# A change to a kernel

A Trainium2 kernel in raw Bass. Each change is traced through the code before it is run; then its result is given, and at the end why.

## The inputs

From the reference program:

~~~python
D_MODEL = 1024
BATCH = 1
SEQ = 256
DEPTH = 2
GRID_W = 64
CTX_LEN = 256
N_MIXERS = 4
Q_BLOCK = 128
CHUNK = 64
ROPE_THETA = 10000.0
NORM_EPS = 1e-6
N_MOD = 9
D_FF = 2816
DIFF_HEADS = 8
DIFF_HEAD_DIM = D_MODEL // DIFF_HEADS // 2
RET_HEADS = 4
RET_KEY_DIM = D_MODEL // RET_HEADS
RET_VAL_DIM = 2 * D_MODEL // RET_HEADS
HGRN_EXPAND = 128
HGRN_HEADS = D_MODEL // HGRN_EXPAND
HGRN_KEY_DIM = HGRN_EXPAND
HGRN_VAL_DIM = D_MODEL // HGRN_HEADS
GQA_HEAD_DIM = 128
GQA_Q_HEADS = D_MODEL // GQA_HEAD_DIM
GQA_KV_HEADS = 2
GQA_GROUP = GQA_Q_HEADS // GQA_KV_HEADS
kernel_name = "hybrid_interleaved_diffusion_trunk"
_drawn_inputs = setup_inputs
def setup_inputs(seed: int = 0) -> dict:
    key = jax.random.key(seed)
    ks = jax.random.split(key, 32)
    D, F = D_MODEL, D_FF
    cnt = [len(range(m, DEPTH, N_MIXERS)) for m in range(N_MIXERS)]
    nA, nB, nC, nD = cnt
    def nrm(i, shape, scale):
        return jax.random.normal(ks[i], shape, jnp.float32) * scale
    gqa_in = D + 2 * GQA_KV_HEADS * GQA_HEAD_DIM
    return {
        "x": nrm(0, (BATCH, SEQ, D), 1.0),
        "c": nrm(1, (BATCH, D), 1.0),
        "ctx": nrm(2, (BATCH, CTX_LEN, D), 1.0),
        "c_ctx": nrm(3, (D,), 1.0),
        "mod_w": nrm(4, (DEPTH, D, N_MOD * D), 0.5 * D ** -0.5),
        "mod_b": nrm(5, (DEPTH, N_MOD * D), 0.02),
        "ffn1_w13": nrm(6, (DEPTH, D, 2 * F), D ** -0.5),
        "ffn1_w2": nrm(7, (DEPTH, F, D), F ** -0.5),
        "ffn2_w13": nrm(8, (DEPTH, D, 2 * F), D ** -0.5),
        "ffn2_w2": nrm(9, (DEPTH, F, D), F ** -0.5),
        "diff_w_in": nrm(10, (nA, D, 3 * D), D ** -0.5),
        "diff_w_out": nrm(11, (nA, D, D), D ** -0.5),
        "diff_lambda": nrm(12, (nA, 4, DIFF_HEAD_DIM), 0.1),
        "diff_subln_g": 1.0 + nrm(13, (nA, 2 * DIFF_HEAD_DIM), 0.02),
        "ret_w_in": nrm(14, (nB, D, 6 * D), D ** -0.5),
        "ret_w_out": nrm(15, (nB, 2 * D, D), (2 * D) ** -0.5),
        "ret_decay_exp": 5.0 + jnp.arange(RET_HEADS, dtype=jnp.float32) + nrm(16, (nB, 2, RET_HEADS), 0.1),
        "hgrn_w_in": nrm(17, (nC, D, 5 * D), D ** -0.5),
        "hgrn_w_out": nrm(18, (nC, D, D), D ** -0.5),
        "hgrn_lb_logits": nrm(19, (DEPTH, D), 0.1),
        "hgrn_norm_g": 1.0 + nrm(20, (nC, HGRN_VAL_DIM), 0.02),
        "gqa_w_in": nrm(21, (nD, D, gqa_in), D ** -0.5),
        "gqa_w_out": nrm(22, (nD, D, D), D ** -0.5),
        "gqa_q_norm_g": 1.0 + nrm(23, (nD, GQA_HEAD_DIM), 0.02),
        "gqa_k_norm_g": 1.0 + nrm(24, (nD, GQA_HEAD_DIM), 0.02),
        "final_norm_g": 1.0 + nrm(25, (D,), 0.02),
    }
def setup_inputs(seed=0):
    import zlib
    import numpy as np
    out = dict(_drawn_inputs(seed))
    spreads = {}
    factors = {'diff_lambda': 3.766, 'diff_subln_g': 8.0, 'final_norm_g': 2.808}
    for name, (base, spread) in spreads.items():
        noise = np.random.default_rng([zlib.crc32(name.encode()), seed]).standard_normal(out[name].shape)
        drawn = base * np.exp(spread * noise) if base else spread * noise
        out[name] = __import__('jax').numpy.asarray(drawn.astype(out[name].dtype))
    for name, factor in factors.items():
        out[name] = (out[name] * factor).astype(out[name].dtype)
    return out
~~~

## The kernel

This version passes the check below. Parts that the changes do not touch are left out, as marked.

~~~python
from contextlib import ExitStack
import concourse.bass as bass
from concourse import mybir
import numpy as np
ALU = mybir.AluOpType
ACT = mybir.ActivationFunctionType
AX = mybir.AxisListType
F32 = mybir.dt.float32
F32R = mybir.dt.float32r
P = 128
D = 1024
DT = D // P
LAT = 256
CTX = 256
TOK = LAT + CTX
TT = TOK // P
F = 2816
FT = F // P
DEPTH = 2
N_MOD = 9
MODT = N_MOD * DT
EPS = 1e-6
GRID_W = 64
THETA = 10000.0
CW = 256
W2_ROWS = (6, 5, 6, 5)
UP_PAIRS = F // CW
DH = 8
DD = 64
LAM_INIT = 0.8 - 0.6 * float(np.exp(np.float64(0.0)))
# ... lines 31 to 40 stand in the diff
    t = np.arange(n_tokens, dtype=np.float32)
    row, col = np.floor(t / GRID_W).astype(np.float32), np.mod(t, GRID_W).astype(np.float32)
    inv = np.float32(THETA) ** (-np.arange(nq, dtype=np.float32) * np.float32(2.0) / np.float32(head_dim // 2))
    cos, sin = [], []
    for pos in (row, col):
# ... lines 46 to 60 left out
C_KEEP = 3 * P + LAT
C_DROPE = C_KEEP
C_RROPE = C_DROPE + 2 * LAT
# ... lines 64 to 83 stand in the diff
        else:
            add("ret_q", q=2, s=2)
            add("ret_k", q=2, s=2)
            add("ret_v", q=4, s=4)
            add("ret_attn")
            add("ret_gate", q=4, s=4, x=16)
# ... lines 90 to 98 stand in the diff
        return t[:, i, :]
    return t[:, bass.ds(i, 1), :].rearrange("p a b -> p (a b)")
def trunk(nc, x, c, ctx_in, c_ctx, mod_w, mod_b, f1_w13, f1_w2, f2_w13, f2_w2, diff_w_in, diff_w_out,
# ... lines 102 to 104 left out
    with ExitStack() as stack:
        def sb(name, shape, dt=F32, where=stack):
            return where.enter_context(nc.sbuf_tensor(name, shape, dt))
        def sem(name):
            return stack.enter_context(nc.semaphore(name))
        hT = sb("hT", [P, DT, TOK])
        xh = sb("xh", [P, DT, TOK], F32R)
# ... lines 112 to 115 left out
        tmp = sb("tmp", [P, 5, TOK])
        keep = sb("keep", [P, C_KEEP])
        ones = sb("ones", [P, P])
        modT = sb("modT", [P, DEPTH * MODT, 2])
        modb = sb("modb", [P, DEPTH * MODT])
        cond = sb("cond", [P, DT, 2])
        gcols = sb("gcols", [P, DT + 1])
        sc1 = sb("sc1", [P, DT, 2])
        gate = sb("gate", [P, DT, 2])
        small = sb("small", [P, 168])
# ... lines 126 to 133 stand in the diff
            uh = sb("uh", [P, FT, TOK], F32R, where=g)
            ul = sb("ul", [P, FT, TOK], F32R, where=g)
        with ExitStack() as g:
            oh = sb("oh", [P, 2 * D // P, LAT], F32R, where=g)
            ol = sb("ol", [P, 2 * D // P, LAT], F32R, where=g)
        region = sb("region", [P, 2 * FT * TOK])
        taken = [0]
        def part(*shape, at=None):
            a = taken[0] if at is None else at
            n = int(np.prod(shape))
            taken[0] = a + n
            assert taken[0] <= 2 * FT * TOK
            names = "abcd"[:len(shape)]
            flat = region[:, a:a + n]
            if len(shape) == 1:
                return flat
            return flat.rearrange(f"p ({' '.join(names)}) -> p {' '.join(names)}",
                                  **{k: v for k, v in zip(names[1:], shape[1:])})
        crows = part(P, at=0)
        brows = part(DEPTH, P)
# ... lines 154 to 163 stand in the diff
        ex = part(2, 2, TOK)
        aTd = part(2, TT, LAT)
        orawd = part(DH, TOK)
        droped = part(2, LAT)
        qr = part(DT, LAT, at=0)
        kr = part(DT, TOK)
        vr = part(TT, 2 * D)
        dec = part(2, TT, LAT)
# ... lines 172 to 187 left out
        pt = stack.enter_context(nc.psum_tensor("pt", [P, 8, TOK], F32))
        SUM, BC = 7, 6
# ... lines 190 to 193 left out
        first_tile_done = sem("first_tile_done")
        evac = [sem("evac0"), sem("evac1")]
        u_hi_done, u_ready = sem("u_hi_done"), sem("u_ready")
        x_ready = sem("x_ready")
        x_hi_done = sem("x_hi_done")
        normed, affine = sem("normed"), sem("affine")
        sq_ready, sq_added = sem("sq_ready"), sem("sq_added")
        sum_ready, var_ready, rstd_ready = sem("sum_ready"), sem("var_ready"), sem("rstd_ready")
# ... lines 202 to 209 stand in the diff
        lam_step, lam_exp = sem("lam_step"), sem("lam_exp")
        rope_landed, swapped, rope_terms, roped = (sem("rope_landed"), sem("swapped"), sem("rope_terms"),
                                                   sem("roped"))
        scored, topped, shifted, exped = sem("scored"), sem("topped"), sem("shifted"), sem("exped")
        share_step, mixed, probs_turned, probs_ready = (sem("share_step"), sem("mixed"), sem("probs_turned"),
                                                        sem("probs_ready"))
        pv_done, o_copied, o_squared, o_summed = sem("pv_done"), sem("o_copied"), sem("o_squared"), sem("o_summed")
        hvar_ready, hrstd_ready, hdiag_ready, hbcast_ready = (sem("hvar_ready"), sem("hrstd_ready"),
                                                              sem("hdiag_ready"), sem("hbcast_ready"))
        o_scaled, o_hi = sem("o_scaled"), sem("o_hi")
        g_step, g_act, expo_ready = sem("g_step"), sem("g_act"), sem("expo_ready")
        dec_sum, dec_exp, dec_done = sem("dec_sum"), sem("dec_exp"), sem("dec_done")
        rscored, rprobs, rpv, rcopied, rsquared, rsummed = (sem("rscored"), sem("rprobs"), sem("rpv"),
                                                            sem("rcopied"), sem("rsquared"), sem("rsummed"))
        rvar, rrstd, rdiag, rbcast, rscaled = sem("rvar"), sem("rrstd"), sem("rdiag"), sem("rbcast"), sem("rscaled")
        gated, gate_hi = sem("gated"), sem("gate_hi")
# ... lines 226 to 236 stand in the diff
            def load(n, slot, pair, src, rows=8, first=False):
                if not first:
                    sp.wait_ge(lo_ready, n - 1)
# ... lines 240 to 249 stand in the diff
            sp.dma_start(crows[3 * DT:3 * DT + 1, :], diff_subln_g).then_inc(rows_landed, 16)
            for L in range(DEPTH):
                sp.dma_start(brows[0:MODT, L, :], mod_b[L].rearrange("(m p) -> m p", p=P)).then_inc(rows_landed, 16)
            for n in range(2):
                sp.dma_start(xrows[:, n, :], x[0, n * P:(n + 1) * P, :]).then_inc(xrows_landed, 16)
# ... lines 255 to 262 stand in the diff
                    v = w13[ph["f"]][ph["L"]].rearrange("(k p) (a j c) -> a p k j c", p=P, a=2, c=CW)
                    def pair(i, first=False):
                        for s in range(2):
# ... lines 266 to 279 stand in the diff
                        "(k p) (j c) -> p k j c", p=P, c=CW)
                    nc_ = len(ph["rows"])
                    with sp.Fori(0, 2) as i:
                        for g in range(2):
                            k0 = 0
                            for e, rows in enumerate(ph["rows"]):
                                n = g * nc_ + e
                                load(2 * q0 + 2 * nc_ * i + n, n % 2, None, column(v[:, k0:k0 + rows], 2 * i + g), rows)
                                k0 += rows
                elif kind in ("diff_qk", "diff_v", "ret_q", "ret_k", "ret_v", "ret_gate"):
                    w, col0, count = {"diff_qk": (diff_w_in, 0, 4), "diff_v": (diff_w_in, 2 * D, 2),
# ... lines 291 to 299 left out
                    with sp.Fori(0, count) as i:
                        for s in range(2):
                            load(2 * (q0 + i) + s, s, None, column(v, 2 * i + s))
                elif kind == "final":
                    for n in range(2):
                        sp.wait_ge(y_copied, DT * (n + 1))
                        sp.dma_start(out[0, n * P:(n + 1) * P, :], yrows[:, n, :]).then_inc(stored, 16)
                    sp.wait_ge(stored, 32)
        @block.gpsimd
# ... lines 309 to 317 stand in the diff
            def power(n, T):
                pool.wait_ge(var_ready, n + 1)
                if n == 0:
# ... lines 321 to 323 left out
            clear(0)
            for d in range(DT):
                pool.wait_ge(sq_ready, d + 1)
                pool.wait_ge(sq_added, d + 1)
                add(d, d % 2, TOK)
            for ph in phases:
# ... lines 330 to 360 stand in the diff
                            pool.wait_ge(sq_added, 9 * n + 4 * i + b + 1)
                            add(None, b % 2, T)
                elif kind == "diff_attn":
                    pool.wait_ge(hvar_ready, 1)
                    nc.gpsimd.tensor_tensor(hrstd, hvar, nhalf.to_broadcast([P, DH * TT]), ALU.pow).then_inc(hrstd_ready, 1)
                elif kind == "ret_attn":
# ... lines 367 to 370 left out
        def _(act):
# ... lines 372 to 387 left out
            for d in range(DT):
                act.wait_ge(h_loaded, d + 1)
                if d >= 2:
                    act.wait_ge(sq_added, d)
                square(0, d, d % 2, d, TOK)
            for s in range(2):
                split(0, s, first=True)
            for ph in phases:
                kind, q0, s0, T = ph["kind"], ph["q"], ph["s"], ph.get("T")
# ... lines 397 to 403 stand in the diff
                            nc.scalar.activation(xh[:, k, b * LAT:(b + 1) * LAT], tmp[:, k % 2, b * LAT:(b + 1) * LAT],
                                                 ACT.Identity, bias=modT[:, m0 + k, b:b + 1],
                                                 scale=sc1[:, k, b:b + 1]).then_inc(x_hi_done, 1)
                elif kind == "up":
                    def pair(i):
                        for t in range(2):
                            tile_done(s0 + i, 0, t, 2 * (q0 + i))
                            nc.scalar.activation(tmp[:, t, 0:T], pt[:, t, 0:T], ACT.Silu).then_inc(evac[0], 1)
                        split(q0 + i + 1, 0)
                        for t in range(2):
                            act.wait_ge(evac[1], 2 * (s0 + i) + t + 1)
                            nc.scalar.copy(row(uh, 2 * i + t)[:, 0:T], tmp[:, 2 + t, 0:T]).then_inc(u_hi_done, 1)
                        split(q0 + i + 1, 1)
# ... lines 417 to 419 left out
                elif kind == "down":
                    nc_, n = len(ph["rows"]), ph["n"]
                    def two_tiles(i):
                        for g in range(2):
                            for e in range(nc_):
# ... lines 425 to 431 left out
                                pair = q0 + nc_ * i + c_ // 2 + 1
# ... lines 433 to 449 left out
                elif kind in ("diff_v", "ret_v"):
                    dst, count = (vd, 2) if kind == "diff_v" else (vr, 4)
# ... lines 452 to 493 left out
                elif kind == "ret_attn":
# ... lines 495 to 507 left out
                    for h in range(RH):
# ... lines 509 to 512 left out
                        for k in range(2):
                            nc.scalar.activation(dec[:, h % 2, 2 + k], gap, ACT.Exp, scale=lgam[:, h:h + 1],
                                                 bias=bias_f[:, 2 * h + k:2 * h + k + 1]).then_inc(dec_exp, 1)
                            nc.scalar.activation(tmp[:, 2 + h % 2, k * LAT:(k + 1) * LAT], gap, ACT.Exp,
                                                 scale=nlgam[:, RH + h:RH + h + 1],
                                                 bias=bias_b[:, 2 * h + k:2 * h + k + 1]).then_inc(dec_exp, 1)
# ... lines 519 to 535 left out
        def _(dve):
            def rest(chunk, s):
                dve.wait_ge(hi_ready, chunk + 1)
                nc.vector.tensor_tensor(wl[:, s], raw[:, s], wh[:, s].bitcast(F32), ALU.subtract).then_inc(lo_ready, 1)
            def tile_done(set_use, s, t, n):
                if t == 0:
# ... lines 542 to 557 stand in the diff
                                        ALU.mult).then_inc(cols_ready, 1)
            dve.wait_ge(turned, 2)
            nc.vector.tensor_copy(modb[:, 0:MODT], pt[:, 5, 0:MODT]).then_inc(unturned, 1)
            dve.wait_ge(turned, 3)
            nc.vector.tensor_copy(modb[:, MODT:2 * MODT], pt[:, 6, 0:MODT]).then_inc(unturned, 1)
            for d in range(DT):
                dve.wait_ge(turned, 4 + d)
                nc.vector.tensor_copy(hT[:, d, :], pt[:, d % 4, :]).then_inc(h_loaded, 1)
            dve.wait_ge(rows_landed, 16 * 8)
            nc.vector.tensor_tensor(lamp, lamr[:, 0:4:2, :], lamr[:, 1:4:2, :], ALU.mult).then_inc(lam_step, 1)
            dve.wait_ge(lam_step, 1)
# ... lines 569 to 576 stand in the diff
                kind, q0, s0, T = ph["kind"], ph["q"], ph["s"], ph.get("T")
                if kind in ("norm", "final"):
                    n, T = ph["n"], T or LAT
# ... lines 580 to 586 stand in the diff
                    dve.wait_ge(rstd_ready, n + 1)
                    for b in range(T // P):
                        nc.vector.tensor_scalar(diag[:, b * P:(b + 1) * P], ident, rstd[:, b:b + 1], None,
                                                ALU.mult).then_inc(diag_ready, 1)
# ... lines 591 to 602 left out
                    m0 = L * MODT + first * DT
# ... lines 604 to 609 left out
                    for k in range(DT):
# ... lines 611 to 613 left out
                        for b in range(halves):
                            cut = slice(b * LAT, (b + 1) * LAT)
                            nc.vector.tensor_scalar(tmp[:, 2 + k % 2, cut], tmp[:, k % 2, cut], sc1[:, k, b:b + 1],
                                                    modT[:, m0 + k, b:b + 1], ALU.mult, ALU.add).then_inc(affine, 1)
                        dve.wait_ge(affine, ph["xh"] + halves * (k + 1))
                        dve.wait_ge(x_hi_done, ph["xh"] + halves * (k + 1))
                        nc.vector.tensor_tensor(xl[:, k, 0:T], tmp[:, 2 + k % 2, 0:T], xh[:, k, 0:T].bitcast(F32),
                                                ALU.subtract).then_inc(x_ready, 1)
# ... lines 622 to 661 stand in the diff
                elif kind == "down":
                    nc_ = len(ph["rows"])
                    dve.wait_ge(cols_ready, 2 * ph["n"])
                    def two_tiles(i):
                        for g in range(2):
                            for e in range(nc_):
                                c_ = g * nc_ + e
                                chunk = 2 * q0 + 2 * nc_ * i + c_
                                if e == nc_ - 1:
                                    for t in range(2):
                                        tile_done(s0 + i, g, t, chunk)
                                        d = 4 * i + 2 * g + t
                                        for b in range(T // LAT):
                                            cut = slice(b * LAT, (b + 1) * LAT)
                                            ins = nc.vector.scalar_tensor_tensor(
                                                row(hT, d)[:, cut], pt[:, 2 * g + t, cut], row(gate, d)[:, b:b + 1],
                                                row(hT, d)[:, cut], ALU.mult, ALU.add)
                                        ins.then_inc(evac[g], 1)
                                if isinstance(chunk, int) and chunk + 2 >= 2 * pairs_total:
                                    continue
                                rest(chunk + 2, c_ % 2)
                    if q0 + 2 * nc_ == pairs_total:
                        for i in range(2):
                            two_tiles(i)
# ... lines 686 to 693 stand in the diff
                    diff = kind == "diff_v"
                    per, count, base = (4, 2, 0) if diff else (2, 4, 16)
                    cos_sin = (lambda t: (droped[:, 0], droped[:, 1])) if diff else (lambda t: (rroped[:, 0, t % 2], rroped[:, 1, t % 2]))
                    def rope(r, bank, tile, table):
                        cos, sin = table
                        dve.wait_ge(swapped, r + 1)
                        nc.vector.tensor_tensor(tmp[:, bank % 2, 0:LAT], pt[:, bank, 0:LAT], sin, ALU.mult).then_inc(rope_terms, 1)
                        nc.vector.tensor_tensor(tile, tile, cos, ALU.mult).then_inc(rope_terms, 1)
# ... lines 702 to 865 left out
        def _(pe):
            state = dict()
            def products(s, nk, hi, lo, T, start, stop, order, marks):
                def one(t, k):
                    a, b = start and k == 0, stop and k == nk - 1
                    cut = slice(t * P, (t + 1) * P)
                    bank = pt[:, s_bank + t, 0:T]
                    nc.tensor.matmul(bank, wh[:, s, k, cut], hi(k), start=a, stop=False)
                    nc.tensor.matmul(bank, wh[:, s, k, cut], lo(k), start=False, stop=False)
                    return nc.tensor.matmul(bank, wl[:, s, k, cut], hi(k), start=False, stop=b)
                s_bank = state["bank"]
                if order == "row":
                    for k in range(nk):
                        marks(k)
                        a = one(0, k)
                        b = one(1, k)
                else:
                    for k in range(nk):
                        a = one(0, k)
                    if stop:
                        a.then_inc(first_tile_done, 1)
                        marks(0)
                    for k in range(nk):
                        b = one(1, k)
                if stop and order == "row":
                    a.then_inc(first_tile_done, 1)
                b.then_inc(chunk_done, 1)
            def claim(s, set_use):
# ... lines 894 to 937 stand in the diff
            pe.wait_ge(keep_landed, 16)
            pe.wait_ge(rows_landed, 16 * 8)
            turn(pt[:, 4, 0:3 * DT + 1], crows[0:3 * DT + 1, :]).then_inc(turned, 1)
            for L in range(DEPTH):
                turn(pt[:, 5 + L, 0:MODT], brows[0:MODT, L, :]).then_inc(turned, 1)
            pe.wait_ge(xrows_landed, 16 * TT)
            for d in range(DT):
                if d >= 4:
                    pe.wait_ge(h_loaded, d - 3)
                for n in range(TT):
                    ins = turn(pt[:, d % 4, n * P:(n + 1) * P], xrows[:, n, d * P:(d + 1) * P])
# ... lines 949 to 957 stand in the diff
                if kind in ("norm", "final"):
                    n, T = ph["n"], T or LAT
                    pe.wait_ge(sq_added, 9 * (n + 1))
                    for b in range(T // P):
                        ins = nc.tensor.matmul(pt[:, SUM, b:b + 1], ssq[:, b * P:(b + 1) * P], ones[:, 0:1], start=True, stop=True)
                    ins.then_inc(sum_ready, 1)
                    pe.wait_ge(diag_ready, ph["dg"] + T // P)
                    nc.tensor.matmul(pt[:, BC, 0:T], ones[:], diag[:, 0:T], start=True, stop=True).then_inc(bcast_ready, 1)
                    if kind == "final":
                        for b in range(2):
                            for d in range(DT):
                                e = DT * b + d
                                pe.wait_ge(y_done, d + 1)
                                if e >= 4:
                                    pe.wait_ge(y_copied, e - 3)
# ... lines 973 to 992 stand in the diff
                    def natural_pair(i, first):
                        for s in range(2):
                            pe.wait_ge(lo_ready, 2 * (q0 + i) + s + 1)
                            claim(s, s0 + i)
                            for n in range(TT):
                                at = pt[:, 2 * s + n // 2, (n % 2) * CW:(n % 2 + 1) * CW]
                                cut = slice(n * P, (n + 1) * P)
                                for k in range(DT):
                                    nc.tensor.matmul(at, xh[:, k, cut], wh[:, s, k, :], start=(k == 0), stop=False)
                                    nc.tensor.matmul(at, xh[:, k, cut], wl[:, s, k, :], start=False, stop=False)
                                    ins = nc.tensor.matmul(at, xl[:, k, cut], wh[:, s, k, :], start=False, stop=(k == DT - 1))
# ... lines 1004 to 1018 left out
                elif kind == "diff_attn":
                    def score(u, b):
# ... lines 1021 to 1024 left out
                        for j in range(2):
                            half = slice(j * DD, (j + 1) * DD)
                            ins = nc.tensor.matmul(pt[:, 2 * b + j, 0:nk],
# ... lines 1028 to 1030 left out
                    def turn_probs(u, b):
# ... lines 1032 to 1035 left out
                        for k in range(k0, TT):
                            ins = turn(pt[:, 4 + b, k * P:(k + 1) * P], ex[:, b, 0, (k - k0) * P:(k - k0 + 1) * P])
                        ins.then_inc(probs_turned, 1)
                    def values(u):
# ... lines 1040 to 1044 left out
                        for k in range(k0, TT):
                            ins = nc.tensor.matmul(pt[:, 6, g * LAT:(g + 1) * LAT], vd[:, k, h * P:(h + 1) * P],
                                                   aTd[:, u % 2, k, :], start=(k == k0), stop=(k == TT - 1))
                        ins.then_inc(pv_done, 1)
                    def sum_head(h):
                        pe.wait_ge(o_squared, h + 1)
                        for b in range(TT):
                            ins = nc.tensor.matmul(pt[:, SUM, TT * h + b:TT * h + b + 1], tmp[:, h % 2, b * P:(b + 1) * P],
# ... lines 1053 to 1165 left out
~~~

## The check

Each version is built for the chip and then run in the instruction-level simulator with its race detector on. The run must end, and the outputs must be finite and agree with the reference within bounds. A version can fail by a data race, a semaphore race, a deadlock, NaN or inf, wrong values, a read of memory that it has not written, or a refusal by the build. The simulator fills memory that was never written with NaN and refuses most reads of bytes that still belong to an earlier tile. The race detector takes semaphore waits and drains, with what follows from them, as order. Queue order serves between TensorE's matmuls and transposes, except in the row-tile case below; on another engine it does not order a compute instruction's write after an earlier compute instruction's read, whatever the distance. It also counts as data races, when nothing orders them, two engines on one PSUM bank and 32-partition quadrant, reads included; two matmuls from different row tiles of one tiling mode into one bank and quadrant; and two Pool instructions in which different Q7 cores both read or both write the same 16 partitions, the cores being counted from each operand's start partition. A wait on an engine's compute instruction covers its earlier compute instructions. Most reads of SBUF or PSUM bytes last written under another tensor's name are refused, padding included.

## Change 1, to the kernel above

~~~diff
--- before.py
+++ after.py
@@ -31,10 +31,11 @@
 RH = 4
 RK = 256
 RV = 512
-EARLY_MODS = 28
-EARLY_NEED = 16
-STAGE = 8
-MODS_PER_PAIR = 4
+UNITS = DEPTH * MODT // 2
+START_UNITS = 2 * DT // 2
+START_ORDER = (1, 0, 3, 2, 5, 4, 7, 6)
+UNIT_STEPS = 2 * DT
+UP_UNITS = 2 * UP_PAIRS - 1
 G_STEPS = 18
 def rope_rows(n_tokens, head_dim):
     nq = head_dim // 4
@@ -64,20 +65,21 @@
 C_ALL = C_RROPE + 4 * LAT
 def plan():
     phases = []
-    at = dict(q=0, s=0, n=0, x=0, u=0, xh=0, dg=0)
+    at = dict(q=0, s=0, n=0, x=0, u=0, xh=0, dg=0, unit=START_UNITS)
     def add(kind, q=0, s=0, n=0, x=0, u=0, **kw):
         phases.append(dict(kind=kind, **at, **kw))
+        at["unit"] += kw.get("units", 0)
         halves = kw["T"] // LAT if kind == "norm" else 0
         for key, v in dict(q=q, s=s, n=n, x=x, u=u, xh=DT * halves, dg=2 * halves).items():
             at[key] += v
     for L in range(DEPTH):
         last = L == DEPTH - 1
         add("norm", n=1, x=DT, L=L, sub=0, T=TOK)
-        add("up", q=UP_PAIRS, s=UP_PAIRS, u=FT, L=L, f=1, T=TOK, mod0=L * MODT + EARLY_MODS, mods=UP_PAIRS)
+        add("up", q=UP_PAIRS, s=UP_PAIRS, u=FT, L=L, f=1, T=TOK, units=min(UP_UNITS, UNITS - at["unit"]))
         add("down", q=8, s=2, L=L, f=1, T=TOK, gate=2, half=0.5, rows=W2_ROWS)
         add("norm", n=1, x=DT, L=L, sub=1, T=TOK)
         if L == 0:
-            add("diff_qk", q=4, s=4)
+            add("diff_qk", q=4, s=4, units=3)
             add("diff_v", q=2, s=2)
             add("diff_attn", x=DH)
             add("down", q=2, s=2, L=L, f=0, T=TOK, gate=5, half=1.0, rows=(8,))
@@ -90,9 +92,10 @@
             add("down", q=4, s=2, L=L, f=0, T=LAT, gate=5, half=1.0, rows=(8, 8))
         add("norm", n=1, x=DT, L=L, sub=2, T=LAT if last else TOK)
         add("up", q=UP_PAIRS, s=UP_PAIRS, u=FT, L=L, f=2, T=LAT if last else TOK,
-            mod0=MODT if L == 0 else None, mods=EARLY_MODS // MODS_PER_PAIR if L == 0 else 0)
+            units=0 if last else UP_UNITS)
         add("down", q=8, s=2, L=L, f=2, T=LAT if last else TOK, gate=8, half=0.5, rows=W2_ROWS)
     add("final", n=1)
+    assert at["unit"] == UNITS
     return phases
 def row(t, i):
     if isinstance(i, int):
@@ -126,8 +129,9 @@
         ident, swap_d, swap_r, gap = keep[:, 0:P], keep[:, P:2 * P], keep[:, 2 * P:3 * P], keep[:, 3 * P:]
         ssq = tmp[:, 4, :]
         diag = tmp[:, 4, :]
+        acc = tmp[:, 4, :].rearrange("p (j c) -> p j c", j=2)
         modw = sb("modw", [P, 2 * DT * P])
-        modw_slot = modw[:].rearrange("p (s k c) -> p s k c", s=2, k=DT)
+        modw_slot = modw[:].rearrange("p (s k c) -> p s k c", s=2, k=DT // 2)
         later, earlier, twice = (modw[:, n * 2 * LAT:(n + 1) * 2 * LAT].rearrange("p (k t) -> p k t", k=2)
                                  for n in range(3))
         with ExitStack() as g:
@@ -154,10 +158,8 @@
         lamr = part(4, DD)
         lamp = part(2, DD)
         decr = part(2 * RH)
-        assert taken[0] <= 2 * TOK
-        in_uh = (FT * TOK - 2 * TOK) // (DT * CW)
-        stage = [part(DT, CW, at=2 * TOK + n * DT * CW if n < in_uh else FT * TOK + 2 * TOK + (n - in_uh) * DT * CW)
-                 for n in range(STAGE)]
+        stage = [part(DT, CW) for _ in range(START_UNITS)]
+        start_acc = [part(2, CW) for _ in range(2)]
         xrows = part(TT, D)
         qk = part(2 * DH, TOK, at=0)
         vd = part(TT, D)
@@ -202,8 +204,9 @@
         diag_ready, bcast_ready = sem("diag_ready"), sem("bcast_ready")
         cols_ready = sem("cols_ready")
         mod_landed = [sem("mod_landed0"), sem("mod_landed1")]
-        mod_used, mod_ready = sem("mod_used"), sem("mod_ready")
-        stage_landed = [sem(f"stage_landed{n}") for n in range(STAGE)]
+        unit_step = sem("unit_step")
+        unit_summed, unit_ready = sem("unit_summed"), sem("unit_ready")
+        stage_landed = [sem(f"stage_landed{n}") for n in range(START_UNITS)]
         keep_landed, xrows_landed, rows_landed = sem("keep_landed"), sem("xrows_landed"), sem("rows_landed")
         ones_ready, turned, unturned = sem("ones_ready"), sem("turned"), sem("unturned")
         cond_ready, h_loaded = sem("cond_ready"), sem("h_loaded")
@@ -226,11 +229,12 @@
         y_done, y_turned, y_copied, stored = sem("y_done"), sem("y_turned"), sem("y_copied"), sem("stored")
         w13 = {1: f1_w13, 2: f2_w13}
         w2 = {1: f1_w2, 2: f2_w2}
-        mod_v = [mod_w[L].rearrange("(k p) (m c) -> p k m c", p=P, c=P) for L in range(DEPTH)]
-        early_v = mod_w[0].rearrange("(k p) (m c) -> p k m c", p=P, c=CW)
-        early_groups = EARLY_MODS // 2
-        def mod_counts(L, group):
-            return L * MODT + (group + 1) * DT
+        unit_v = [mod_w[L].rearrange("(k p) (m c) -> p k m c", p=P, c=CW) for L in range(DEPTH)]
+        start_mine = START_UNITS // 2
+        def units_of(L, group):
+            return (L * MODT + (group + 1) * DT) // 2
+        def start_sum(position):
+            return pt[:, (4, 5, 0, 1, 2, 3)[position % 6], 0:4]
         block = stack.enter_context(nc.Block())
         @block.sync
         def _(sp):
@@ -240,10 +244,6 @@
                 sp.dma_start(raw[:, slot, 0:rows, :], src).then_inc(raw_landed[slot], 16)
             def column(v, j):
                 return v[:, :, j, :] if isinstance(j, int) else v[:, :, bass.ds(j, 1), :].rearrange("p k j c -> p k (j c)")
-            def early(g):
-                if g >= STAGE:
-                    sp.wait_ge(mod_used, 2 * (g - STAGE + 1))
-                sp.dma_start(stage[g % STAGE], early_v[:, :, g, :]).then_inc(stage_landed[g % STAGE], 16)
             sp.dma_start(keep[:], consts[:, 0:C_KEEP]).then_inc(keep_landed, 16)
             for k, src in enumerate((c, c_ctx.rearrange("(a n) -> a n", a=1), final_norm_g.rearrange("(a n) -> a n", a=1))):
                 sp.dma_start(crows[k * DT:(k + 1) * DT, :], src.rearrange("a (k p) -> (a k) p", p=P)).then_inc(rows_landed, 16)
@@ -255,8 +255,8 @@
                 sp.dma_start(xrows[:, 2 + n, :], ctx_in[0, n * P:(n + 1) * P, :]).then_inc(xrows_landed, 16)
             sp.dma_start(lamr, diff_lambda[0].partition_broadcast(P)).then_inc(rows_landed, 16)
             sp.dma_start(decr, ret_decay_exp[0].rearrange("r h -> (r h)").partition_broadcast(P)).then_inc(rows_landed, 16)
-            for g in range(STAGE):
-                early(g)
+            for g in range(START_UNITS):
+                sp.dma_start(stage[g], unit_v[0][:, :, g, :]).then_inc(stage_landed[g], 16)
             for ph in phases:
                 kind, q0 = ph["kind"], ph["q"]
                 if kind == "up":
@@ -266,14 +266,7 @@
                             load(2 * (q0 + i) + s, s, q0 + i, column(v[s], i), first=first)
                     if q0 == 0:
                         pair(0, first=True)
-                        for g in range(STAGE, early_groups):
-                            if g == (STAGE + early_groups) // 2:
-                                pair(1)
-                            early(g)
-                        rest = 2
-                    else:
-                        rest = 0
-                    with sp.Fori(rest, UP_PAIRS) as i:
+                    with sp.Fori(0 if q0 else 1, UP_PAIRS) as i:
                         pair(i)
                 elif kind == "down":
                     v = (w2[ph["f"]][ph["L"]] if ph["f"] else (diff_w_out if ph["L"] == 0 else ret_w_out)[0]).rearrange(
@@ -309,9 +302,10 @@
         def _(pool):
             nc.gpsimd.memset(ones[:], 1.0).then_inc(ones_ready, 1)
             nc.gpsimd.memset(nhalf, -0.5).then_inc(ones_ready, 1)
-            def clear(n):
+            def clear(n, units=0):
                 if n:
                     pool.wait_ge(bcast_ready, n)
+                    pool.wait_ge(unit_summed, units)
                 nc.gpsimd.memset(ssq, 0.0).then_inc(sq_added, 1)
             def add(count, slot, T):
                 nc.gpsimd.tensor_tensor(ssq[:, 0:T], ssq[:, 0:T], tmp[:, slot, 0:T], ALU.add).then_inc(sq_added, 1)
@@ -330,31 +324,27 @@
                 kind = ph["kind"]
                 if kind in ("norm", "final"):
                     power(ph["n"], ph.get("T", LAT))
-                elif kind == "up" and ph["mods"]:
-                    L, m0 = ph["mod0"] // MODT, ph["mod0"]
-                    early_left = ph["q"] == 0
-                    def fetch(m, slot):
-                        src = mod_v[L]
-                        j = m - L * MODT
+                if ph.get("units"):
+                    u0 = ph["unit"]
+                    def fetch(u, e, L):
+                        if not (isinstance(u, int) and u == START_UNITS):
+                            pool.wait_ge(unit_step, UNIT_STEPS * (u - 1 - start_mine) + UNIT_STEPS // 2 * (e + 1))
+                        j = u - L * MODT // 2
+                        src = unit_v[L][:, e * DT // 2:(e + 1) * DT // 2]
                         src = src[:, :, j, :] if isinstance(j, int) else src[:, :, bass.ds(j, 1), :].rearrange("p k m c -> p k (m c)")
-                        pool.dma_start(modw_slot[:, slot], src).then_inc(mod_landed[slot], 16)
-                    if early_left:
-                        fetch(m0, 0)
-                        fetch(m0 + 1, 1)
-                    else:
-                        for n in range(2):
-                            pool.wait_ge(mod_used, m0 + n - 1)
-                            fetch(m0 + n, n)
-                    for n in range(2, MODS_PER_PAIR):
-                        pool.wait_ge(mod_used, m0 + n - 1)
-                        fetch(m0 + n, n % 2)
-                    with pool.Fori(1, ph["mods"]) as i:
-                        for n in range(MODS_PER_PAIR):
-                            pool.wait_ge(mod_used, m0 + MODS_PER_PAIR * i + n - 1)
-                            fetch(m0 + MODS_PER_PAIR * i + n, n % 2)
-                elif kind == "down":
+                        pool.dma_start(modw_slot[:, e], src).then_inc(mod_landed[e], 16)
+                    for e in range(2):
+                        fetch(u0, e, u0 // (MODT // 2))
+                    for L in range(DEPTH):
+                        a = max(u0 + 1, L * MODT // 2)
+                        b = min(u0 + ph["units"], (L + 1) * MODT // 2)
+                        if a < b:
+                            with pool.Fori(a, b) as u:
+                                for e in range(2):
+                                    fetch(u, e, L)
+                if kind == "down":
                     n, T = ph["n"], ph["T"]
-                    clear(n)
+                    clear(n, ph["unit"])
                     with pool.Fori(0, 2) as i:
                         for b in range(4):
                             pool.wait_ge(sq_ready, DT * n + 4 * i + b + 1)
@@ -397,7 +387,7 @@
                 if kind == "norm":
                     n, x0, m0 = ph["n"], ph["x"], ph["L"] * MODT + 3 * ph["sub"] * DT
                     act.wait_ge(cols_ready, 2 * n + 1)
-                    act.wait_ge(mod_ready, mod_counts(ph["L"], 3 * ph["sub"] + 1))
+                    act.wait_ge(unit_ready, units_of(ph["L"], 3 * ph["sub"] + 1))
                     for k in range(DT):
                         act.wait_ge(normed, DT * n + k + 1)
                         for b in range(T // LAT):
@@ -542,16 +532,34 @@
                     dve.wait_ge(first_tile_done, 2 * set_use + s + 1)
                 else:
                     dve.wait_ge(chunk_done, n + 1)
-            def mod_out(m, b):
-                dve.wait_ge(mod_used, m + 1)
-                bias = modb[:, m:m + 1] if isinstance(m, int) else modb[:, bass.ds(m, 1)]
-                nc.vector.tensor_scalar(row(modT, m), pt[:, 4 + b, 0:2], bias, None, ALU.add).then_inc(mod_ready, 1)
+            def unit(u, at, w, landed):
+                for k in range(DT):
+                    if k % (DT // 2) == 0:
+                        dve.wait_ge(*landed(k // (DT // 2)))
+                    for j in range(2):
+                        if k:
+                            dve.wait_ge(unit_step, UNIT_STEPS * u + 2 * k + j - 1)
+                            nc.vector.scalar_tensor_tensor(at[:, j], w(k), cond[:, k, j:j + 1], at[:, j],
+                                                           ALU.mult, ALU.add).then_inc(unit_step, 1)
+                        else:
+                            nc.vector.tensor_scalar(at[:, j], w(k), cond[:, k, j:j + 1], None, ALU.mult).then_inc(unit_step, 1)
+            def unit_bias(u, position, at):
+                dve.wait_ge(unit_summed, position + 1)
+                two = slice(2 * u, 2 * u + 2) if isinstance(u, int) else bass.ds(2 * u, 2)
+                nc.vector.tensor_tensor(modT[:, two, :], at.rearrange("p (t j) -> p t j", t=2),
+                                        modb[:, two].rearrange("p (t j) -> p t j", j=1).broadcast_to([P, 2, 2]),
+                                        ALU.add).then_inc(unit_ready, 1)
+            def late_unit(u):
+                unit(u - start_mine, acc, lambda k: modw_slot[:, k // (DT // 2), k % (DT // 2), :],
+                     lambda e: (mod_landed[e], 16 * (u - START_UNITS + 1)))
+            def late_bias(u, odd):
+                unit_bias(u, u, pt[:, 4 + odd, 0:4])
             def mean(dst, src, width):
                 return nc.vector.tensor_scalar(dst, src, 1.0 / width, EPS, ALU.mult, ALU.add)
             def gate_columns(ph):
                 L, sub = ph["L"], ph["sub"]
                 m0 = L * MODT + (3 * sub + 2) * DT
-                dve.wait_ge(mod_ready, mod_counts(L, 3 * sub + 2))
+                dve.wait_ge(unit_ready, units_of(L, 3 * sub + 2))
                 if ph["n"]:
                     dve.wait_ge(normed, DT * ph["n"])
                 nc.vector.tensor_scalar(gate[:], modT[:, m0:m0 + DT, :], 1.0 if sub == 1 else 0.5, None,
@@ -569,8 +577,16 @@
             nc.vector.tensor_reduce(lam2, lamp, AX.X, ALU.add).then_inc(lam_step, 1)
             nc.vector.tensor_copy(lgam, decr).then_inc(g_step, 1)
             dve.wait_ge(unturned, 2)
-            for m in range(EARLY_NEED):
-                mod_out(m, m % 2)
+            dve.wait_ge(cond_ready, 3)
+            for w in range(start_mine):
+                if w >= 2:
+                    dve.wait_ge(unit_summed, 2 * (w - 2) + 2)
+                if w == start_mine - 1:
+                    for position in range(2):
+                        unit_bias(START_ORDER[position], position, start_sum(position))
+                unit(w, start_acc[w % 2], lambda k: stage[2 * w][:, k, :], lambda e: (stage_landed[2 * w], 16))
+            for position in range(2, START_UNITS):
+                unit_bias(START_ORDER[position], position, start_sum(position))
             for s in range(2):
                 rest(s, s)
             for ph in phases:
@@ -580,7 +596,7 @@
                     if kind == "norm":
                         L, first = ph["L"], 3 * ph["sub"]
                         m0 = L * MODT + (first + 1) * DT
-                        dve.wait_ge(mod_ready, mod_counts(L, first + 1))
+                        dve.wait_ge(unit_ready, units_of(L, first + 1))
                         nc.vector.tensor_scalar(sc1[:], modT[:, m0:m0 + DT, :], 1.0, None, ALU.add).then_inc(cols_ready, 1)
                     dve.wait_ge(sum_ready, n + 1)
                     mean(var[:, 0:T // P], pt[:, SUM, 0:T // P], D).then_inc(var_ready, 1)
@@ -622,40 +638,35 @@
                     if not (n == 0):
                         gate_columns(ph)
                 elif kind == "up":
-                    def pair(i, mods, first=False):
-                        m = None if not mods else ph["mod0"] + MODS_PER_PAIR * i
-                        behind = first or not mods
-                        if not behind:
-                            mod_out(m, 0)
+                    u0 = ph["unit"]
+                    def pair(i, units):
+                        if units:
+                            late_bias(u0 + 2 * i - 2, u0 % 2)
+                            late_unit(u0 + 2 * i - 1)
                         rest(2 * (q0 + i + 1), 0)
-                        if not behind:
-                            mod_out(m + 1, 1)
+                        if units:
+                            late_bias(u0 + 2 * i - 1, (u0 + 1) % 2)
+                            late_unit(u0 + 2 * i)
                         for t in range(2):
                             tile_done(s0 + i, 1, t, 2 * (q0 + i) + 1)
                             dve.wait_ge(evac[0], 2 * (s0 + i) + t + 1)
                             nc.vector.tensor_tensor(tmp[:, 2 + t, 0:T], tmp[:, t, 0:T], pt[:, 2 + t, 0:T],
                                                     ALU.mult).then_inc(evac[1], 1)
-                            if not behind and t == 0:
-                                mod_out(m + 2, 0)
                         for t in range(2):
                             dve.wait_ge(u_hi_done, ph["u"] + 2 * i + t + 1)
                             nc.vector.tensor_tensor(row(ul, 2 * i + t)[:, 0:T], tmp[:, 2 + t, 0:T],
                                                     row(uh, 2 * i + t)[:, 0:T].bitcast(F32), ALU.subtract).then_inc(u_ready, 1)
                         rest(2 * (q0 + i + 1) + 1, 1)
-                        if not behind:
-                            mod_out(m + 3, 1)
-                        if first and q0 == 0:
-                            for e in range(EARLY_NEED, EARLY_MODS):
-                                mod_out(e, e % 2)
-                        if first and mods:
-                            for e in range(MODS_PER_PAIR):
-                                mod_out(m + e, e % 2)
-                    pair(0, ph["mods"] > 0, first=True)
-                    if ph["mods"]:
-                        with dve.Fori(1, ph["mods"]) as i:
+                    pair(0, False)
+                    if ph["units"]:
+                        late_unit(u0)
+                    beside = 1 + ph["units"] // 2
+                    if beside > 1:
+                        with dve.Fori(1, beside) as i:
                             pair(i, True)
-                    if ph["mods"] < UP_PAIRS:
-                        with dve.Fori(max(1, ph["mods"]), UP_PAIRS) as i:
+                        late_bias(u0 + ph["units"] - 1, u0 % 2)
+                    if beside < UP_PAIRS:
+                        with dve.Fori(beside, UP_PAIRS) as i:
                             pair(i, False)
                     if ph["n"] == 1:
                         gate_columns(dict(L=0, sub=0, n=0))
@@ -686,8 +697,16 @@
                     else:
                         with dve.Fori(0, 2) as i:
                             two_tiles(i)
-                elif kind in ("diff_qk", "ret_q", "ret_k"):
-                    with dve.Fori(0, (2 if kind != "diff_qk" else 4)) as i:
+                elif kind == "diff_qk":
+                    for i in range(4):
+                        rest(2 * (q0 + i + 1), 0)
+                        if i < ph["units"]:
+                            late_unit(ph["unit"] + i)
+                        rest(2 * (q0 + i + 1) + 1, 1)
+                        if i < ph["units"]:
+                            late_bias(ph["unit"] + i, (ph["unit"] + i) % 2)
+                elif kind in ("ret_q", "ret_k"):
+                    with dve.Fori(0, 2) as i:
                         for s in range(2):
                             rest(2 * (q0 + i + 1) + s, s)
                 elif kind in ("diff_v", "ret_v"):
@@ -894,44 +913,35 @@
                 if not (isinstance(set_use, int) and set_use == 0):
                     pe.wait_ge(evac[s], 2 * set_use)
                 state["bank"] = 2 * s
-            def mod_tile(m, w, b):
-                if not (isinstance(m, int) and m < 2):
-                    pe.wait_ge(mod_ready, m - 1)
-                for k in range(DT):
-                    ins = nc.tensor.matmul(pt[:, 4 + b, 0:2], w(k), cond[:, k, :], start=(k == 0), stop=(k == DT - 1))
-                ins.then_inc(mod_used, 1)
-            def early_mod(m):
-                g = m // 2
-                pe.wait_ge(stage_landed[g % STAGE], 16 * (g // STAGE + 1))
-                mod_tile(m, lambda k: stage[g % STAGE][:, k, (m % 2) * P:(m % 2 + 1) * P], m % 2)
+            def start_unit(position, u):
+                pe.wait_ge(stage_landed[u], 16)
+                for t in range(2):
+                    for k in range(DT):
+                        ins = nc.tensor.matmul(start_sum(position)[:, 2 * t:2 * t + 2], stage[u][:, k, t * P:(t + 1) * P],
+                                               cond[:, k, :], start=(k == 0), stop=(k == DT - 1))
+                ins.then_inc(unit_summed, 1)
+            def sum_unit(w, at, out_):
+                pe.wait_ge(unit_step, UNIT_STEPS * (w + 1))
+                for t in range(2):
+                    for j in range(2):
+                        ins = nc.tensor.matmul(out_[:, 2 * t + j:2 * t + j + 1], at[:, j, t * P:(t + 1) * P], ones[:, 0:1],
+                                               start=True, stop=True)
+                ins.then_inc(unit_summed, 1)
+            def sum_late(u, odd):
+                pe.wait_ge(unit_ready, u - 1)
+                sum_unit(u - start_mine, acc, pt[:, 4 + odd, 0:4])
             def x_tiles(T):
                 return (lambda k: xh[:, k, 0:T]), (lambda k: xl[:, k, 0:T])
-            def linear_pair(ph, i, T, first, x0, mods):
+            def linear_pair(ph, i, T, first, x0, units=()):
                 hi, lo = x_tiles(T)
-                m0 = None if not mods else ph["mod0"] + MODS_PER_PAIR * i
                 for s in range(2):
                     pe.wait_ge(lo_ready, 2 * (ph["q"] + i) + s + 1)
                     claim(s, ph["s"] + i)
                     if first:
                         products(s, DT, hi, lo, T, True, True, "row", lambda k: pe.wait_ge(x_ready, x0 + k + 1) if s == 0 else None)
                     else:
-                        def between(_, s=s):
-                            if mods:
-                                late_mod_at(ph, i, 2 * s)
-                        products(s, DT, hi, lo, T, True, True, "tile", between)
-                        if mods:
-                            late_mod_at(ph, i, 2 * s + 1)
-                if first and ph["q"] == 0:
-                    for m in range(EARLY_NEED, EARLY_MODS):
-                        early_mod(m)
-                if first and mods:
-                    for e in range(MODS_PER_PAIR):
-                        late_mod_at(ph, i, e)
-            def late_mod_at(ph, i, e):
-                m = ph["mod0"] + MODS_PER_PAIR * i + e
-                slot = e % 2
-                pe.wait_ge(mod_landed[slot], 16 * ((ph["mod0"] - EARLY_MODS) // 2 + 2 * i + e // 2 + 1))
-                mod_tile(m, lambda k: modw_slot[:, slot, k, :], slot)
+                        products(s, DT, hi, lo, T, True, True, "tile",
+                                 lambda _: sum_late(*units[s]) if s < len(units) else None)
             def turn(dst, src):
                 n = src.shape[0]
                 return nc.tensor.transpose(dst, src, ident[0:n, 0:n])
@@ -949,9 +959,15 @@
                 ins.then_inc(turned, 1)
             pe.wait_ge(cond_ready, 3)
             pe.wait_ge(unturned, 2)
-            for m in range(EARLY_NEED):
-                early_mod(m)
             pe.wait_ge(ones_ready, 1)
+            pe.wait_ge(h_loaded, DT)
+            for position, u in enumerate(START_ORDER):
+                if position >= 6:
+                    pe.wait_ge(unit_ready, position - 5)
+                if u % 2:
+                    start_unit(position, u)
+                else:
+                    sum_unit(u // 2, start_acc[u // 2 % 2], start_sum(position))
             pe.wait_ge(h_loaded, DT)
             for ph in phases:
                 kind, q0, s0, T = ph["kind"], ph["q"], ph["s"], ph.get("T")
@@ -973,20 +989,29 @@
                                 turn(pt[:, e % 4, 0:P], ylast[:, d, b * P:(b + 1) * P]).then_inc(y_turned, 1)
                 elif kind == "up":
                     x0 = ph["x"] - DT
-                    linear_pair(ph, 0, T, True, x0, ph["mods"] > 0)
-                    if ph["mods"]:
-                        with pe.Fori(1, ph["mods"]) as i:
-                            linear_pair(ph, i, T, False, x0, True)
-                    if ph["mods"] < UP_PAIRS:
-                        with pe.Fori(max(1, ph["mods"]), UP_PAIRS) as i:
-                            linear_pair(ph, i, T, False, x0, False)
+                    u0 = ph["unit"]
+                    linear_pair(ph, 0, T, True, x0)
+                    beside = 1 + ph["units"] // 2
+                    if beside > 1:
+                        with pe.Fori(1, beside) as i:
+                            linear_pair(ph, i, T, False, x0, [(u0 + 2 * i - 2, u0 % 2), (u0 + 2 * i - 1, (u0 + 1) % 2)])
+                        sum_late(u0 + ph["units"] - 1, u0 % 2)
+                    if beside < UP_PAIRS:
+                        with pe.Fori(beside, UP_PAIRS) as i:
+                            linear_pair(ph, i, T, False, x0)
                 elif kind in ("diff_qk", "ret_q", "ret_k", "ret_gate"):
                     count, T = {"diff_qk": (4, TOK), "ret_q": (2, LAT), "ret_k": (2, TOK), "ret_gate": (4, LAT)}[kind]
                     fresh = kind in ("diff_qk", "ret_q")
                     if fresh:
-                        linear_pair(ph, 0, T, True, ph["x"] - DT, False)
-                    with pe.Fori(1 if fresh else 0, count) as i:
-                        linear_pair(ph, i, T, False, None, False)
+                        linear_pair(ph, 0, T, True, ph["x"] - DT)
+                    if kind == "diff_qk":
+                        for i in range(1, count):
+                            u = ph["unit"] + i - 1
+                            linear_pair(ph, i, T, False, None, [(u, u % 2)])
+                        pe.wait_ge(unit_ready, ph["unit"] + ph["units"])
+                    else:
+                        with pe.Fori(1 if fresh else 0, count) as i:
+                            linear_pair(ph, i, T, False, None)
                 elif kind in ("diff_v", "ret_v"):
                     diff = kind == "diff_v"
                     per, count, base = (4, 2, 0) if diff else (2, 4, 16)
~~~

### Trace

1. The diff in order.
   - Constants: 28 early columns become 8 start units, with UNITS = 72, UNIT_STEPS = 16 and UP_UNITS = 21.
   - `plan`: a running `unit`, with `units` on the `up` and `diff_qk` phases.
   - `acc` is a third name for `tmp[:, 4]`, beside `ssq` and `diag`; `modw_slot` is recut to two halves of 4 x 256.
   - `region`: 8 stages plus two `start_acc`.
   - Semaphores: `unit_step`, `unit_summed`, `unit_ready` replace `mod_used`, `mod_ready`.
   - Helpers `unit_v`, `units_of`, `start_sum` (banks 4,5,0,1,2,3).
   - sync: 8 stage loads, and the early reloads go.
   - Pool: `clear` gains a `unit_summed` wait; `fetch` goes by units.
   - ScalarE: the norm waits on `unit_ready`.
   - DVE: `unit`, `unit_bias`, the late forms, the start loop, and new `up` and `diff_qk` bodies; `gate_columns` waits on `unit_ready`.
   - PE: `start_unit`, `sum_unit`, `sum_late`, `linear_pair` with units.

2. Plan counts. `unit` begins at 8. Layer 0 first `up`: min(21, 64) = 21, reaching 29. `diff_qk`: 3, reaching 32. Layer 0 second `up`: 21, reaching 53. Layer 1 first `up`: min(21, 19) = 19, reaching 72. The last `up` has 0. `assert at["unit"] == UNITS` holds.

3. Space in `region`, in fp32 elements: crows 128, brows 256, lamr 256, lamp 128, decr 8, stages 8 x 2048 = 16384, start_acc 2 x 512 = 1024, xrows 4096. The sum is 22280, against 2*22*512 = 22528, so `part`'s assertion passes with 248 elements (992 bytes) left.

4. Start on DVE and PE. For w = 0 and 1, DVE accumulates stages 0 and 2 into the two `start_acc`. Is `start_acc[0]` rewritten at w = 2 while PE reads it? `dve.wait_ge(unit_summed, 2 * (w - 2) + 2)` is 2, and position 1 is unit 0, the reader. At w = 3 the value 4 covers position 3, unit 2. Within a unit, operation (k, j) waits for 2k+j-1 steps, which include (k-1, j).

5. Could the start block itself? PE positions 6 and 7 wait `unit_ready` 1 and 2. DVE issues those two biases before unit 3's products, once its wait at w = 3 has seen `unit_summed` 4, which positions 0 to 3 give. Position 7 then needs `unit_step` 64, which unit 3 gives. No cycle. Banks 4 and 5 are reused after their biases; banks 0 to 3 follow `pe.wait_ge(h_loaded, DT)`, and bank 5's bias-row copy is covered by `unturned` 2. After the start `unit_ready` is 8, which is what norm 0 needs: `units_of(0, 1)` = 16/2 = 8.

6. Fetches. For u = 8 there is no wait and both halves are fresh. For u = 9, half 0 waits 16*(9-1-4)+8 = 72; unit 8 is the fifth accumulation and starts at 64, so 8 steps have consumed its first half. Half 1 waits 80. At u = 28 the waits are 376 and 384, by the same rule. `mod_landed[e]` for u is 16*(u-7), one DMA per unit and half. The range from 32 crosses the layer as 33..35 and 36..52, with `j = u - 36` in the second. Correct.

7. First `up`, u0 = 8, `beside` = 11. DVE: `pair(0, False)`, `late_unit(8)`. At i = 1 it does bias 8, unit 9, bias 9, unit 10. PE at i = 1 sums unit 8 between the two tiles of s = 0 and unit 9 in s = 1. Its `lo_ready` chunks were made by DVE in pair 0, so PE can arrive. At i = 10, units 26 and 27 are biased and 28 is accumulated; `sum_late(28)` and `late_bias(28)` close it. `unit_ready` gains 21 and reads 29.

8. Banks of late sums: `sum_late(8)` waits `unit_ready` 7, which is position 6, the last user of bank 4. `sum_late(9)` waits 8, position 7 in bank 5. The parity stays u % 2 for u0 = 8, 32 and 53. Each PE write follows the DVE read two units back.

9. Shared bytes `tmp[:, 4]`. Does Pool clear them under a live accumulator? `clear(n, ph["unit"])` in the first down waits `unit_summed` 29, and unit 28 is the 29th sum. The down after attention waits 32. The DVE wait on the diagonal broadcast before normalising is in left-out lines and is not judged, but x tiles that feed the first pair derive from that broadcast.

10. `diff_qk`, ph unit 29: DVE at i = 0, 1, 2 accumulates 29, 30, 31 and biases each after a `rest`. PE sums them at pairs 1, 2, 3 in s = 0. DVE's bias at i = 0 waits on PE pair 1, whose chunk 2*(q0+1) is already split. `pe.wait_ge(unit_ready, ph["unit"] + ph["units"])` is 32, reached by the third bias. The phase completes.

11. Every consumer of `unit_ready` against the supply, in DVE order:
   - First `up` end, gate L0 sub 0: 24/2 = 12, supply 29.
   - Norm n = 1: scale 40/2 = 20; gate 48/2 = 24; supply 29.
   - Norm n = 2, layer 0 sub 2: scale, group 7, 64/2 = 32; supply exactly 32.
   - The same norm then ends with `if not (n == 0): gate_columns(ph)`. There `units_of(L, 3 * sub + 2)` = `units_of(0, 8)` = 72/2 = 36. The supply is 32.

12. Can anything else raise `unit_ready` from 32 to 36? Its only increment is in `unit_bias`, on DVE. Units 32 to 35 are accumulated and biased inside the second `up` of layer 0, which DVE issues after this norm. No branch intervenes: the phase has kind "norm", n = 2, L = 0, sub = 2. The old code had 28 + 44 = 72 columns ready by then, exactly its `mod_counts(0, 8)`; the new split moves the last four units of layer 0 beyond the wait. DVE therefore waits on its own later instructions.

13. The other engines do not rescue it. Pool may fetch unit 32, since `unit_step` reaches 16*28 = 448. PE can run the first chunks of that `up` from already split weights, then needs `lo_ready` from DVE. ScalarE then stalls behind `evac`. All stop.

14. The remaining demands: norm 3 needs 44 and gate 48 of 53; norms 4 and 5 need up to 72 of 72. Operands are legal: `ones[:, 0:1]` and `acc` are fp32 SBUF for PE, and `unit_bias` takes one PSUM input.

15. Weighing. Start, fetch, bank and accumulator hand-offs close on printed waits. The wait for 36 in norm 2 is met on every schedule with only 32 increments ahead of it on the same queue. The forecast is a deadlock in layer 0's third norm.

Verdict before the run: it deadlocks (chance of passing: 3 in 100).

### Result

The version deadlocked.

~~~text
DeadlockException: Deadlock detected!
simulate(): machine quiescent with 7 timeline(s) still parked — deadlock:
  Core 0: DVE waits for an instruction of its own.
  The program has branches, so an instruction said to be still to come may never run.
  Core 0: DVE is stuck at I-4806 (EventSemaphore, just before kernel.py:565): unit_ready (Sem126) is 32 and must be >= 36. DVE I-4864 (TensorTensor, kernel.py:549) would add 1, but comes 32 instructions after this wait, on the same engine; 5 more instructions would add to it.
  Core 0: PE is stuck at I-12173 (FusedRegOps, just before kernel.py:892): lo_ready (Sem103) is 56 and must be >= 57. DVE I-4809 (TensorTensor, kernel.py:529) would add 1, but comes 2 instructions after I-4806, where DVE is stuck; 55 more instructions would add to it.
  Core 0: ACT is stuck at I-2000 (TensorCopy, kernel.py:405): evac1 (Sem107) is 42 and must be >= 43. DVE I-4812 (TensorTensor, kernel.py:653) would add 1, but comes 4 instructions after I-4806, where DVE is stuck; 33 more instructions would add to it.
  Core 0: SP is stuck at I-11837 (FusedRegOps, just before kernel.py:244): lo_ready (Sem103) is 56 and must be >= 57. DVE I-4809 (TensorTensor, kernel.py:529) would add 1, but comes 2 instructions after I-4806, where DVE is stuck; 55 more instructions would add to it.
  Core 0: PL is stuck at I-11898 (FusedRegOps, just before kernel.py:335): unit_step (Sem124) is 448 and must be >= 456. DVE I-4823 (TensorScalarPtr, kernel.py:545) would add 1, but comes 10 instructions after I-4806, where DVE is stuck; 95 more instructions would add to it.
~~~

## Trying a fix

Steps 11 and 12 found this fault: the norm with n = 2 ends in `gate_columns(ph)`. DVE I-4806 there waits for `unit_ready` 36 with 32 supplied, and its own I-4864 comes later. The gate columns must follow the units of the second `up`.

~~~diff
--- before.py
+++ after.py
@@ -636,5 +636,5 @@
                         nc.vector.tensor_tensor(xl[:, k, 0:T], tmp[:, 2 + k % 2, 0:T], xh[:, k, 0:T].bitcast(F32),
                                                 ALU.subtract).then_inc(x_ready, 1)
-                    if not (n == 0):
+                    if n not in (0, 2):
                         gate_columns(ph)
                 elif kind == "up":
@@ -671,4 +671,6 @@
                     if ph["n"] == 1:
                         gate_columns(dict(L=0, sub=0, n=0))
+                    elif ph["n"] == 3:
+                        gate_columns(dict(L=0, sub=2, n=2))
                 elif kind == "down":
                     nc_ = len(ph["rows"])
~~~

At the end of the second `up`, `unit_ready` is 53, so the wait for 36 passes. `cols_ready` still goes 5, 6, 7, and the following `down` waits for 6. The old `gate` is no longer read by then. Later norms need 44, 48, then at most 72, all supplied. The risk is layer 1, which the deadlock hid: left-out retention lines reuse `modw` as `later`, `earlier` and `twice`, and DVE rather than PE now reads the weights there. Chance of passing: 77 in 100.

The patched version passed the check.

The pass confirms that the moved call ends the deadlock and that layer 1, which the stop had hidden, holds in the simulator; the patched version was not run on a chip. The two hunks ran only together. The patch cures the fault and adds no wait. It keeps every unit and gives up only the early place of that one gate. The forecast's words on the reuse of `modw` guessed at left-out lines.

## Why change 1 failed

The deciding rule comes from the code and the message: an in-order queue cannot pass a wait that only its own later instructions meet. Before the change, 28 + 44 = 72 columns, exactly `mod_counts(0, 8)`, preceded the same gate call, so its place in the norm was safe. The Trainium skill's hang page lists unsatisfiable semaphore waits as a cause of hangs, so a chip would likely hang too (not run).

The trace in hindsight. The forecast of a deadlock was right, and steps 11 and 12 decided it. Step 13's value 448 for `unit_step` matches the message, which also shows Pool parked at the next wait, for 456. The recounts of plan units (29, 32, 53, 72), region space (22280 of 22528) and group demands agree with the code. Step 5 misnames one thing: what it calls unit 3 is DVE's accumulation w = 3, which is unit 6 from `stage[6]`; unit 3 itself is summed by PE in `start_unit`. The order that the step finds holds.

Step 9's order between the diagonal broadcast and the accumulator rests partly on left-out lines. The patched version keeps those lines, and its pass supports steps 4 to 10 in the simulator.

To carry over. When work that feeds a counting semaphore is regrouped or spread over later phases, tabulate for every waiter the value it needs against the increments that do not themselves depend on its passing, above all where waiter and producer share an in-order engine.
